# A change to a kernel

A Trainium2 kernel in raw Bass. Each change is traced through the code before it is run; then its result is given, and at the end why.

## The inputs

From the reference program:

~~~python
D_MODEL = 2048
BATCH = 1
SEQ = 128
DEPTH = 2
DEC_BATCH = 1
DEC_SEQ = 128
PAST_LEN = 128
GRID_W = 64
HEAD_DIM = 64
BLK = 128
A_HEADS = 8
A_KV_HEADS = 2
A_GROUP = A_HEADS // A_KV_HEADS
WIN = 128
DIFF_HEADS = 4
DIFF_V_DIM = 2 * HEAD_DIM
NA_HEADS = 8
NA_ROWS = 8
NA_COLS = 16
F_GROUPS = 4
F_GROUP_W = 128
N_BRANCH = 4
BR_W = A_HEADS * HEAD_DIM
IN_W = A_HEADS * HEAD_DIM + 2 * A_KV_HEADS * HEAD_DIM + 2 * DIFF_HEADS * 2 * HEAD_DIM + DIFF_HEADS * DIFF_V_DIM + 3 * NA_HEADS * HEAD_DIM + F_GROUPS * F_GROUP_W
N_GROUPS = 4
EXP_PER_GROUP = 4
N_EXPERTS = N_GROUPS * EXP_PER_GROUP
TOP_K = 2
D_EXPERT = 256
ROPE_BASE = 10000.0
EPS = 1e-6
NEG = -1e30
kernel_name = 'hybrid_diffusion_prefix_trunk_step'
F32 = jnp.float32
_drawn_inputs = setup_inputs
def setup_inputs(seed: int = 0) -> dict:
    key = jax.random.key(seed)
    ks = iter(jax.random.split(key, 40))
    def nrm(shape, scale=1.0):
        return jax.random.normal(next(ks), shape, F32) * scale
    D = D_MODEL
    return {
        'x_prompt': nrm((BATCH, SEQ, D)),
        'x_sample': nrm((DEC_BATCH, DEC_SEQ, D)),
        'cache_attn_k': nrm((DEC_BATCH, DEPTH, PAST_LEN, A_KV_HEADS, HEAD_DIM)),
        'cache_attn_v': nrm((DEC_BATCH, DEPTH, PAST_LEN, A_KV_HEADS, HEAD_DIM)),
        'cache_diff_k': nrm((DEC_BATCH, DEPTH, PAST_LEN, DIFF_HEADS, 2, HEAD_DIM)),
        'cache_diff_v': nrm((DEC_BATCH, DEPTH, PAST_LEN, DIFF_HEADS, DIFF_V_DIM)),
        'cache_na_k': nrm((DEC_BATCH, DEPTH, PAST_LEN, NA_HEADS, HEAD_DIM)),
        'cache_na_v': nrm((DEC_BATCH, DEPTH, PAST_LEN, NA_HEADS, HEAD_DIM)),
        'c': nrm((DEC_BATCH, D)),
        'c_ctx': nrm((D,)),
        'w_mod': nrm((DEPTH, D, 6 * D), D ** -0.5),
        'b_mod': nrm((DEPTH, 6 * D), 0.01),
        'norm1_g': 1.0 + nrm((DEPTH, D), 0.05),
        'w_in': nrm((DEPTH, D, IN_W), D ** -0.5),
        'attn_sink': nrm((DEPTH, A_HEADS)),
        'diff_lambda': nrm((DEPTH, 4, HEAD_DIM), 0.1),
        'diff_sub_g': 1.0 + nrm((DEPTH, DIFF_V_DIM), 0.05),
        'na_rpb': nrm((DEPTH, NA_HEADS, 2 * NA_ROWS - 1, 2 * NA_COLS - 1), 0.1),
        'w_branch': nrm((DEPTH, N_BRANCH, BR_W, D), BR_W ** -0.5),
        'w_gate': nrm((DEPTH, D, N_BRANCH * D), D ** -0.5),
        'b_gate': nrm((DEPTH, N_BRANCH * D), 0.01),
        'w_out': nrm((DEPTH, D, D), D ** -0.5),
        'norm2_g': 1.0 + nrm((DEPTH, D), 0.05),
        'w_router_group': nrm((DEPTH, D, N_GROUPS), D ** -0.5),
        'b_router_group': nrm((DEPTH, N_GROUPS), 0.01),
        'w_router_expert': nrm((DEPTH, D, N_EXPERTS), D ** -0.5),
        'b_router_expert': nrm((DEPTH, N_EXPERTS), 0.01),
        'w_exp_gate': nrm((DEPTH, N_EXPERTS, D, D_EXPERT), D ** -0.5),
        'w_exp_up': nrm((DEPTH, N_EXPERTS, D, D_EXPERT), D ** -0.5),
        'w_exp_down': nrm((DEPTH, N_EXPERTS, D_EXPERT, D), D_EXPERT ** -0.5),
        'final_g': 1.0 + nrm((D,), 0.05),
    }
def setup_inputs(seed=0):
    import zlib
    import numpy as np
    out = dict(_drawn_inputs(seed))
    spreads = {}
    factors = {'b_gate': 3.48,
     'b_router_group': 3.093,
     'attn_sink': 8.0,
     'na_rpb': 2.879,
     'b_router_expert': 3.01}
    for name, (base, spread) in spreads.items():
        noise = np.random.default_rng([zlib.crc32(name.encode()), seed]).standard_normal(out[name].shape)
        drawn = base * np.exp(spread * noise) if base else spread * noise
        out[name] = __import__('jax').numpy.asarray(drawn.astype(out[name].dtype))
    for name, factor in factors.items():
        out[name] = (out[name] * factor).astype(out[name].dtype)
    return out
~~~

## The kernel

This version passes the check below. Parts that the changes do not touch are left out, as marked.

~~~python
import math
from contextlib import ExitStack
import numpy as np
import concourse.bass as bass
from concourse import mybir
F32 = mybir.dt.float32
F32R = mybir.dt.float32r
U32 = mybir.dt.uint32
I32 = mybir.dt.int32
ALU = mybir.AluOpType
ACT = mybir.ActivationFunctionType
AX = mybir.AxisListType
P = 128
TILES = 2
PROMPT, SAMPLE = 0, 1
COLS = 512
# ... lines 17 to 27 left out
def need(engine, semaphore, count):
    if not (isinstance(count, int) and count <= 0):
        engine.wait_ge(semaphore, count)
class Cursor:
    def __init__(self):
        self.at = {}
        self.loop = None
        self.first = False
    def next(self, name):
        k = self.at.get(name, 0)
        self.at[name] = k + 1
        if self.loop is None:
            return k
        register, first, start, rates = self.loop
        return (register - first) * rates.get(name, 0) + k
    def done(self, name):
        k = self.next(name)
        self.at[name] -= 1
        return k
    def parity(self, name, slots):
        return self.at.get(name, 0) % slots
    def rounds(self, engine, count, body, left_out=None):
        start = dict(self.at)
        self.first = True
        body(0)
        self.first = False
        rates = {n: k - start.get(n, 0) for n, k in self.at.items()}
        for n, k in (left_out or {}).items():
            self.at.setdefault(n, 0)
            rates[n] = rates.get(n, 0) + k
        start = dict(self.at)
        if count == 1:
            return
        with engine.Fori(1, count) as i:
            self.loop = (i, 1, start, rates)
            body(i)
            self.loop = None
        for n, k in start.items():
            if self.at[n] != k:
                assert self.at[n] - k == rates[n]
                self.at[n] = k + rates[n] * (count - 1)
# ... lines 69 to 93 left out
    earlier = (t[:, None] < t[None, :]).astype(np.float32)
# ... lines 95 to 97 left out
    places, at = {}, 0
# ... lines 99 to 102 left out
def trunk(nc, io, places, sizes):
    D = io["x_prompt"].shape[2]
    DEPTH = io["attn_sink"].shape[0]
    NK = D // P
    NE, DE, IN_W = sizes
    NCH = D // COLS
    MODS = 6 * D // COLS
    UPC = NK // KB
    FIRST = 2 * D // COLS
    def mod_stage(l, stage):
        spans = {"fourier": [(l, MODS - 4, MODS - 3)], "attention": [(l, MODS - 3, MODS)]}
        if l + 1 < DEPTH:
            spans = {"fourier": [(l, MODS - 4, MODS - 2)], "attention": [(l, MODS - 2, MODS), (l + 1, 0, 4)],
                     "norm": [(l + 1, 4, FIRST)]}
        return [(m, c) for m, a, b in spans.get(stage, []) for c in range(a, b)]
# ... lines 118 to 120 left out
    STORES = 1 + 2 * NCH
# ... lines 122 to 125 left out
    IN_CHUNKS = IN_W // COLS
    IN_REST = IN_W - IN_CHUNKS * COLS
    GROUP_N = 4
    PER = NE // GROUP_N
    DOWN = GROUP_N * NCH
    LAYER_CHUNKS = IN_CHUNKS + 1 + (2 * 4 + NCH) * NCH + NE + DOWN
    EARLY = range(3, 3 + SPLIT_SLOTS * HALVES)
    W_OUT_SLOTS = {"unit": NCH} | {f"{n}{i}": NCH // RAW_SLOTS for n in ("in", "split") for i in range(RAW_SLOTS)}
    LAM = [0.8 - 0.6 * math.exp(-0.3 * l) for l in range(DEPTH)]
    with ExitStack() as ctx:
# ... lines 136 to 148 left out
        in_high = place("in_high", [P, NK, TILES, P], F32R)
# ... lines 150 to 166 left out
        hid_high = place("hid_high", [P, NE * 2, TILES, P], F32R, at=region)
        hid_low = place("hid_low", [P, NE * 2, TILES, P], F32R, at=region + 4 * NE * 2 * TILES * P)
# ... lines 169 to 172 left out
        normed = place("normed", [P, TILES, D], at=region + 4 * NE * 4 * TILES * P - 16384)
# ... lines 174 to 186 left out
        unsort = place("unsort", [P, GROUP_N, TILES, P], F32R, at=spot[0] - 4096)
# ... lines 188 to 201 left out
        spans = place("spans", [P, 2, NE], I32, at=spot[0] - 256)
# ... lines 203 to 207 left out
        sort_windows = place("sort_windows", [P, TILES, GROUP_N, P], at=region + 12288)
        by_token = place("by_token", [P, TILES, D], at=region + 16384)
        unsort_rest = place("unsort_rest", [P, TILES, P], F32R, at=region + 4 * NE * 4 * TILES * P)
# ... lines 211 to 237 left out
        banks = [ctx.enter_context(nc.psum_tensor(f"bank{i}", [P, 512], F32)) for i in range(8)]
        turn_banks, mod_bank = banks[5:7], banks[7]
        back_banks = (turn_banks, (banks[4], mod_bank))
# ... lines 241 to 250 left out
        hid_turned, hid_high_ready, hid_stored = sem("hid_turned"), sem("hid_high_ready"), sem("hid_stored")
# ... lines 252 to 276 left out
        sort_summed, slots_high, slots_low = sem("sort_summed"), sem("slots_high"), sem("slots_low")
        slots_kept = sem("slots_kept")
        windows_ready, window_high, window_low = sem("windows_ready"), sem("window_high"), sem("window_low")
        out_sorted_high, out_back, added = sem("out_sorted_high"), sem("out_back"), sem("added")
# ... lines 281 to 310 left out
        def _(sp):
# ... lines 312 to 347 left out
            for l in range(DEPTH):
# ... lines 349 to 366 left out
                def w_in_pair(i):
                    for h in range(2):
# ... lines 369 to 376 left out
                        if h == 0 and at.first:
                            need(sp, added, NCH * l)
# ... lines 379 to 382 left out
                at.rounds(sp, IN_CHUNKS // 2, w_in_pair)
# ... lines 384 to 386 left out
                def mixers():
                    beside = mod_stage(l, "fourier") + mod_stage(l, "attention")
                    load_mods(beside[:1])
                    sp.wait_ge(chunk_read, LAYER_CHUNKS * l + IN_CHUNKS + 1)
# ... lines 391 to 396 left out
                def gates(n):
                    for b in range(4):
                        for j in range(UPC):
                            load(unit("w_gate", (n + (l * 4 + b) * NCH) * UPC + j))
# ... lines 401 to 417 left out
                        load(unit("w_branch", n + (l * 4 + b) * NCH))
# ... lines 419 to 426 left out
                def gate_mod(n, e):
                    load_dense([z[:, :, :] for z in gate_mod_w], l * MODS + GATE_MODS + NCH * (e // UPC) + n, e % UPC)
                def w_out(quarter):
                    for m in range(NCH):
                        load(unit("w_out", (m + l * NCH) * UPC + quarter))
                at.rounds(sp, NCH, gates, W_OUT_SLOTS)
                w_out(NCH - 1)
# ... lines 434 to 443 left out
                def experts(i):
                    for h in range(2):
                        for j in range(UPC):
# ... lines 447 to 449 left out
                            sp.dma_start(raw_w[:, slot, :, :], unit("w_exp_gate_up", (i * 2 + h + l * NE) * UPC + j)).then_inc(raw_in[slot], 16)
                        if h == 0 and at.first:
                            routing()
                at.rounds(sp, NE // 2, experts)
                def down(n):
                    for j in range(NE * DE // P // KB):
                        load(unit("w_exp_down", (n + l * NCH) * (NE * DE // P // KB) + j))
                at.rounds(sp, NCH, down)
            sp.wait_ge(added, NCH * DEPTH - 2)
# ... lines 459 to 467 left out
        def _(act):
# ... lines 469 to 506 left out
            def modulate_quarter(l, g):
                act.wait_ge(scales_ready, KB * l + g + 1)
                for t in range(TILES):
# ... lines 510 to 512 left out
                    for k in range(KB):
                        kk = g * KB + k
                        done = act.activation(full[:, t, k * P:(k + 1) * P], turn_banks[t][:, k * P:(k + 1) * P], ACT.Identity,
# ... lines 516 to 518 left out
                    act.activation(in_high[:, g * KB:(g + 1) * KB, t, :],
# ... lines 520 to 525 left out
            for l in range(DEPTH):
# ... lines 527 to 533 left out
                def copy_proj(col, width, after):
                    at.next("chunk")
# ... lines 536 to 545 left out
                at.at["chunk"] = at.at.get("chunk", 0) - 1
                mods_done()
                def w_in_pair(i):
                    for h in range(2):
# ... lines 550 to 553 left out
                        if h or not at.first:
                            copy_proj.pair = (l * LAYER_CHUNKS + h + 1) % 2
                            copy_proj((i * 2 + h - 1) * COLS, COLS, 2)
                        else:
                            at.next("chunk")
# ... lines 559 to 562 left out
                at.rounds(act, IN_CHUNKS // 2, w_in_pair)
                split_high(IN_REST)
                split_high(IN_REST)
                copy_proj.pair = (l * LAYER_CHUNKS + 1) % 2
# ... lines 567 to 569 left out
                copy_proj.pair = l * LAYER_CHUNKS % 2
# ... lines 571 to 588 left out
                def copy_qk(j):
# ... lines 590 to 592 left out
                    for i in range(TURNS[j]):
                        n = min(4, n_blocks(b, t) - 4 * i)
                        act.wait_ge(qk_turned, at.next("qk") + 1)
                        act.activation(qk_t[:, j % 2, 4 * i:4 * i + n, :],
                                       turn_banks[i % 2][:, 0:n * P].rearrange("p (k n) -> p k n", n=P), ACT.Copy,
                                       scale=HD ** -0.5 if i == 0 else 1.0).then_inc(qk_ready, 1)
                def exps(G):
# ... lines 600 to 606 left out
                    for r in range(4):
                        bank, c = score_row(G, r, t)
                        k = 4 * (G % 2) + r
                        done = act.activation(e_buf[:, G % 2, r * w:(r + 1) * w], bank[:, c:c + w], ACT.Exp,
                                              bias=neg_top[:, k:k + 1], accum_out=esum[:, k:k + 1])
                    done.then_inc(exp_ready, 1)
                def copy_p(G):
# ... lines 614 to 617 left out
                    for h in range((n + 3) // 4):
                        m = min(4, n - 4 * h)
                        copied = act.activation(p_t[:, 4 * h:4 * h + m, :],
                                                turn_banks[h][:, 0:m * P].rearrange("p (k n) -> p k n", n=P), ACT.Copy)
# ... lines 622 to 654 left out
                def gate_pair(b):
                    return (l * LAYER_CHUNKS + IN_CHUNKS + 1 + 2 * b) % 2
                def sigmoids(b, after, done_s, width=COLS):
                    act.wait_ge(unit_used, (at.done("unit") - after) * HALVES)
                    need(act, chunk_read, at.done("chunk") - 1)
# ... lines 660 to 662 left out
                def copy_rows():
                    act.wait_ge(rows_turned, l + 1)
                    act.activation(row_t[:, :], turn_banks[0][0:2 * TILES * NK, 0:P], ACT.Copy).then_inc(rows_copied, 1)
                    act.wait_ge(rows_copied, l + 1)
                    act.dma_start(rows_dram[l].rearrange("a (q n) -> (a q) n", n=P), row_t[:, :]).then_inc(rows_out, 16)
                def gates(n):
                    for b in range(4):
# ... lines 670 to 681 left out
                        at.next("chunk")
# ... lines 683 to 686 left out
                        at.next("chunk")
                        if b == 1 and not at.first:
                            w_out_splits()
                def merged_copies():
                    for t in range(TILES):
                        act.wait_ge(merged_turned, at.next("merged") + 1)
                        act.activation(merged_t_high[:, :, t, :], turn_banks[t][:, :].rearrange("p (k n) -> p k n", n=P), ACT.Copy).then_inc(merged_high, 1)
                def w_out_splits():
                    for m in range(NCH):
                        split_high()
                        at.next("chunk")
                at.rounds(act, NCH, gates, W_OUT_SLOTS | {"chunk": NCH, "merged": TILES})
# ... lines 699 to 703 left out
                at.at["chunk"] += NCH
                for part in range(3):
                    act.wait_ge(chunk_read, at.done("chunk") - 2 + part)
# ... lines 707 to 731 left out
                def unsort_copies():
                    act.wait_ge(unsort_turned, l + 1)
                    for h in range(2):
                        act.activation(unsort[:, 2 * h:2 * h + 2, :, :].rearrange("p g t n -> p (g t n)"), turn_banks[h][:, :], ACT.Copy).then_inc(unsort_ready, 1)
                    act.activation(unsort_rest[:, :, :].rearrange("p t n -> p (t n)"), mod_bank[:, 0:TILES * P], ACT.Copy).then_inc(unsort_ready, 1)
                def gate_values(pair, after):
                    act.wait_ge(unit_used, (at.done("unit") - after) * HALVES)
                    need(act, chunk_read, at.done("chunk") - 1)
                    for t in range(TILES):
                        done = act.activation(sig[:, t, 0:DE], banks[2 * pair + t][:, 0:DE], ACT.Silu)
                    done.then_inc(gate_ready, 1)
                def hid_copy(e):
                    act.wait_ge(hid_turned, at.next("hid") + 1)
                    act.activation(hid_high[:, :, :, :].rearrange("p k t n -> p (k t n)")[:, bass.ds(e * 512, 512)],
                                   turn_banks[hid_copy.bank][:, :], ACT.Copy).then_inc(hid_high_ready, 1)
# ... lines 747 to 752 left out
                def experts(g):
                    first = None if at.first else act.value_load(spans[0:1, 0, bass.ds(g * PER, 1)], min_val=0, max_val=P)
                    for h in range(PER):
                        later = h or not at.first
                        for j in range(UPC):
# ... lines 758 to 766 left out
                            if j == 1 and later:
                                gate_values((l * LAYER_CHUNKS + LAYER_CHUNKS - DOWN + h + 1) % 2, 2)
                        hid_copy.bank = (h + 1) % 2
                        if later:
                            hid_copy(g * PER + (h - 1))
                        else:
                            at.next("hid")
                        at.next("chunk")
                at.at["unit"] -= SPLIT_SLOTS
                for i in range(SPLIT_SLOTS):
                    at.at[f"in{(at.at['unit'] + i) % RAW_SLOTS}"] -= 1
                for name, n in (("hid", 1), ("window", UPC)):
# ... lines 779 to 787 stand in the diff
                    act.wait_ge(unit_used, (at.done("unit") - after) * HALVES)
                    need(act, out_back, n)
                    for t in range(TILES):
                        done = act.activation(sorted_high[:, t, :], banks[2 * pair + t][:, :], ACT.Copy)
                    done.then_inc(out_sorted_high, 1)
                def down_pair(i):
                    for h in range(2):
                        for g in range(GROUP_N):
                            split_high()
                            split_high()
                            if h or g or not at.first:
# ... lines 799 to 807 stand in the diff
                    sum_squares(part)
            act.wait_ge(root_ready, 2 * DEPTH + 1)
            for h in range(2):
                cols = slice(h * D // 2, (h + 1) * D // 2)
                act.wait_ge(gain_applied, 1)
                act.activation(gained[:, SAMPLE, cols], gained[:, SAMPLE, cols], ACT.Copy,
                               scale=rstd[:, SAMPLE:SAMPLE + 1]).then_inc(sample_scaled, 1)
        @block.vector
        def _(dve):
# ... lines 817 to 892 left out
            def low_quarter(l, g):
                for t in range(TILES):
                    dve.wait_ge(norm_high, 2 * KB * l + TILES * g + t + 1)
                    dst = slice(g * KB, (g + 1) * KB)
                    dve.tensor_tensor(in_low[:, dst, t, :], full[:, t, :].rearrange("p (k n) -> p k n", n=P),
                                      in_high[:, dst, t, :].bitcast(F32), ALU.subtract).then_inc(norm_low, 1)
            def norm2(l, mod_units=0):
# ... lines 900 to 907 left out
                for i in range(2 * KB):
# ... lines 909 to 912 left out
                    for k in range(KB):
                        kk = g * KB + k
                        done = dve.tensor_scalar(by_token_t[:, kk, t, :], turn_banks[i % 2][:, k * P:(k + 1) * P],
# ... lines 916 to 942 left out
            for l in range(DEPTH):
# ... lines 944 to 948 left out
                def w_in_pair(i):
                    unit_rows(i)
                    for d in range(DENSE):
                        slot = at.parity("dense", 2)
                        def products(k):
# ... lines 954 to 962 left out
                        split_low(beside=products)
                        if l and at.first and d < 2:
                            low_quarter(l, 2 * d + 1)
                        split_low(beside=lambda h: products(HALVES + h))
                    at.next("chunk")
                    at.next("chunk")
                at.rounds(dve, IN_CHUNKS // 2, w_in_pair)
                for j in range(UPC):
                    split_low(IN_REST)
                at.next("chunk")
                dve.wait_ge(chunk_read, LAYER_CHUNKS * l + IN_CHUNKS + 1)
# ... lines 974 to 1008 left out
                dense_store(l, IN_MODS, DENSE, turn_banks[0][:, 0:8 * DENSE])
# ... lines 1010 to 1017 left out
                def tops(G):
# ... lines 1019 to 1021 left out
                    for h in range(2):
                        bank, _ = score_row(G, h, t)
                        dve.tensor_reduce(top[:, k + h:k + 4:2], bank[:, 0:2 * w].rearrange("p (r n) -> p r n", n=w), AX.X, ALU.max)
# ... lines 1025 to 1084 left out
                def merge(pair, b, n, after):
                    at.next("chunk")
                    dve.drain()
                    dve.wait_ge(chunk_read, at.next("chunk"))
# ... lines 1089 to 1099 left out
                def proj_pair(b):
                    return (l * LAYER_CHUNKS + IN_CHUNKS + 2 + 2 * b) % 2
                dve.memset(bg_raw[:, :], 0.0).then_inc(bg_clear, 1)
                def add_to_x(m, after):
                    at.next("chunk")
                    pair = (l * LAYER_CHUNKS + IN_CHUNKS + 1 + m) % 2
# ... lines 1106 to 1112 left out
                def merged_rest():
                    for t in range(TILES):
                        dve.wait_ge(merged_high, at.next("merged") + 1)
                        dve.tensor_tensor(merged_t_low[:, :, t, :], turn_banks[t][:, :].rearrange("p (k n) -> p k n", n=P),
                                          merged_t_high[:, :, t, :].bitcast(F32), ALU.subtract).then_inc(merged_low, 1)
                def unit_products(e, u):
                    c, j = e // UPC, e % UPC
                    slot = e % 2
                    def products(h):
# ... lines 1122 to 1130 left out
                    return products
                def gate_mod_store(c, n):
                    dense_store(l, GATE_MODS + NCH * c + n, 1, mod_bank[:, 8 * c:8 * c + 8])
                def gates(n):
                    r = at.next("bg")
                    for b in range(4):
                        later = b or not at.first
                        for j in range(UPC):
# ... lines 1139 to 1148 left out
                            if b == 2 and j < 2 and not at.first:
                                add_to_x(NCH - 2 + j, 2)
# ... lines 1151 to 1169 left out
                at.at["chunk"] = LAYER_CHUNKS * l + IN_CHUNKS + 1
                at.rounds(dve, NCH, gates, {n: k for n, k in W_OUT_SLOTS.items() if n == "unit"} | {"chunk": NCH + 2, "merged": TILES, "dense_store": 1})
                split_low()
                split_low()
                merge(proj_pair(3), 3, NCH - 1, 2)
                merged_rest()
                gate_mod_store(1, NCH - 1)
# ... lines 1177 to 1222 left out
                count, one_window, first = ranks[:, 96:100], ranks[:, 100:104], ranks[:, 104:108]
# ... lines 1224 to 1229 left out
                dve.tensor_tensor(place_in, before, ends[:, 0:4].unsqueeze(1).broadcast_to([P, TILES, GROUP_N]), ALU.add)
                dve.tensor_tensor(count, ends[:, 1:5], ends[:, 0:4], ALU.subtract)
                dve.drain()
                dve.tensor_tensor(same, place_in, groups_of[:, :, 0:4], ALU.mult)
                dve.tensor_scalar(one_window, count, float(P), None, ALU.is_le)
# ... lines 1235 to 1241 left out
                for i, v in enumerate((first, count)):
                    done = dve.tensor_copy(spans[:, i, :].rearrange("p (g e) -> p g e", g=GROUP_N),
                                           v.unsqueeze(2).broadcast_to([P, GROUP_N, PER]))
                done.then_inc(sort_ready, 1)
                dve.tensor_tensor(in_window, rank.unsqueeze(2).broadcast_to([P, TILES, GROUP_N]),
                                  first.unsqueeze(1).broadcast_to([P, TILES, GROUP_N]), ALU.subtract)
# ... lines 1248 to 1262 left out
                for t in range(TILES):
                    for g in range(GROUP_N):
                        done = dve.tensor_scalar(sort_windows[:, t, g, :], numbers[:, 0:P], in_window[:, t, g:g + 1], None, ALU.is_equal)
                done.then_inc(windows_ready, 1)
                for _ in range(2 * KB):
                    mod_step(len(mod_stage(l, "turn back")) * UPC // (2 * KB))
                mod_step(0)
                for q in range(NK // 2):
                    dve.wait_ge(slots_kept, NK // 2 * l + q + 1)
                    src = banks[2 + q % 2][:, :].rearrange("p (k n) -> p k n", k=2)[:, :, 0:P]
                    dve.tensor_tensor(win_low[:, 2 * q:2 * q + 2, :], src, win_high[:, 2 * q:2 * q + 2, :].bitcast(F32), ALU.subtract).then_inc(slots_low, 1)
                    if q in EARLY:
                        split_early((q - EARLY[0]) % HALVES)
                def comb_copy():
                    dve.wait_ge(comb_sorted, l + 1)
                    dve.tensor_copy(comb[:, :, :].rearrange("p t e -> p (t e)"), banks[4][:, 0:TILES * NE])
                    dve.drain()
                def hidden(pair, e):
                    n = at.next("hidden")
                    dve.wait_ge(gate_ready, n + 1)
                    need(dve, hid_turned, n)
                    for t in range(TILES):
                        done = dve.scalar_tensor_tensor(prod[:, t, DE:2 * DE], banks[2 * pair + t][:, DE:2 * DE], comb[:, t, bass.ds(e, 1)],
                                                        sig[:, t, 0:DE], ALU.mult, ALU.mult)
                    done.then_inc(chunk_read, 1)
                def hid_rest(e, bank):
                    dve.wait_ge(hid_high_ready, at.next("hid") + 1)
                    cols = bass.ds(e * 512, 512)
                    dve.tensor_tensor(hid_low[:, :, :, :].rearrange("p k t n -> p (k t n)")[:, cols], turn_banks[bank][:, :],
                                      hid_high[:, :, :, :].rearrange("p k t n -> p (k t n)")[:, cols].bitcast(F32),
                                      ALU.subtract).then_inc(hid_stored, 1)
                first_pair = (l * LAYER_CHUNKS + LAYER_CHUNKS - DOWN) % 2
# ... lines 1295 to 1301 left out
                def experts(g):
                    first = None if at.first else dve.value_load(spans[0:1, 0, bass.ds(g * PER, 1)], min_val=0, max_val=P)
                    for h in range(PER):
                        later = h or not at.first
                        for j in range(UPC):
# ... lines 1307 to 1314 left out
                            if j == 1:
                                if later:
                                    hidden((first_pair + h + 1) % 2, g * PER + (h - 1))
                                else:
                                    at.next("hidden")
                        if later:
                            hid_rest(g * PER + (h - 1), (h + 1) % 2)
                        else:
                            at.next("hid")
                for name, n in (("hidden", 1), ("hid", 1), ("window", UPC), ("unit", SPLIT_SLOTS)):
# ... lines 1325 to 1332 stand in the diff
                    need(dve, out_back, n)
                    for t in range(TILES):
                        done = dve.tensor_tensor(sorted_low[:, t, :], banks[2 * pair + t][:, :], sorted_high[:, t, :].bitcast(F32), ALU.subtract)
                    done.then_inc(chunk_read, 1)
                def apply_gain(cols):
                    dve.drain()
                    for t in range(TILES):
                        done = dve.tensor_tensor(gained[:, t, cols], x[:, t, cols], final_gain[:, cols], ALU.mult)
                    return done
                def add_back(n, out):
                    dve.drain()
                    dve.wait_ge(out_back, at.next("add_back") * GROUP_N + GROUP_N)
# ... lines 1345 to 1348 left out
                    dve.tensor_tensor(x[:, :, cols], x[:, :, cols], prod[:, :, :], ALU.add).then_inc(added, 1)
                def down_pair(i):
                    for h in range(2):
                        for g in range(GROUP_N):
                            split_low()
                            split_low()
                            if h or g or not at.first:
# ... lines 1356 to 1361 stand in the diff
                                else:
                                    at.next("add_back")
# ... lines 1364 to 1370 stand in the diff
                sorted_rest((first_pair + 1) % 2)
                if l == DEPTH - 1:
                    apply_gain(slice(2 * COLS, 3 * COLS))
                add_back(NCH - 1, back_banks[1])
            apply_gain(slice(3 * COLS, D)).then_inc(gain_applied, 1)
            root_mean_square()
            for h in range(2):
# ... lines 1378 to 1380 left out
        def _(pe):
            at = Cursor()
            def chunk(highs, lows, first_block, blocks, width=COLS, bias=None, before=None):
                pair = at.parity("chunk", 2)
                need(pe, chunk_read, at.next("chunk") - 1)
# ... lines 1386 to 1406 left out
            def mod_units(units):
                for _ in range(units):
# ... lines 1409 to 1428 left out
            def dense_sums(out, acc, chunks, count):
                need(pe, dense_stored, at.next("dense_sum") - 1)
                pe.wait_ge(dense_used, count)
                for d in chunks:
                    for k in range(4):
                        for w in range(2):
                            i = (d * 4 + k) * 2 + w
                            done = pe.matmul(out[:, i:i + 1], acc[:, d, w, k * P:(k + 1) * P], one, start=True, stop=True)
# ... lines 1437 to 1442 stand in the diff
                    done = pe.matmul(banks[4][:, t * 32:t * 32 + 20], by_token_t[:, k, t, :], router_raw[:, k, :], start=k == 0, stop=k == NK - 1)
                return done
            def turn_quarter(l, g):
                for t in range(TILES):
                    i = 2 * KB * l + TILES * g + t
                    pe.wait_ge(quarter_scaled, i + 1)
                    need(pe, quarter_full, i - 1)
                    for k in range(KB):
                        done = turn(turn_banks[t], k * P, normed[:, t, (g * KB + k) * P:(g * KB + k + 1) * P])
                    done.then_inc(quarter_turned, 1)
            def norm2(mods=0):
                for i in range(2 * KB):
# ... lines 1455 to 1459 left out
                    for k in range(KB):
                        done = turn(turn_banks[i % 2], k * P, normed[:, t, (g * KB + k) * P:(g * KB + k + 1) * P])
# ... lines 1462 to 1466 left out
                route_logits(2 * KB - 2)
                pe.wait_ge(norm_full, at.done("norm_group"))
                route_logits(2 * KB - 1).then_inc(routed, 1)
            pe.wait_ge(start_in, 16 * (3 + DEPTH + 2 * DEPTH))
            turn(mod_bank, 0, normed[0:2 * NK, 0, 0:P], 2 * NK)
            for l in range(DEPTH):
# ... lines 1473 to 1489 stand in the diff
                        turn_quarter(l, j + 1)
                    pe.wait_ge(norm_low, 2 * KB * l + TILES * (j + 1))
                def w_in_pair(i):
                    for h in range(2):
                        chunk(in_high, in_low, 0, NK, before=before_unit if at.first and h == 0 else None)
                at.rounds(pe, IN_CHUNKS // 2, w_in_pair)
                chunk(in_high, in_low, 0, NK, IN_REST)
                dense_sums(turn_banks[0], in_mod_acc, range(DENSE), DENSE_LAYER * l + DENSE_IN)
                at.at["dense_done"] = DENSE_LAYER * l + DENSE_IN
                pe.wait_ge(chunk_read, LAYER_CHUNKS * l + IN_CHUNKS + 1)
# ... lines 1500 to 1512 left out
                def turn_qk(j):
# ... lines 1514 to 1533 left out
                    for i in range(TURNS[j]):
                        need(pe, qk_ready, at.next("qk") - (i > 0))
                        for k, src in enumerate(srcs[4 * i:4 * i + 4]):
                            done = turn(turn_banks[i % 2], k * P, src)
                        done.then_inc(qk_turned, 1)
                def scores(G):
# ... lines 1540 to 1543 left out
                    for r, (q, k, half, head) in enumerate(heads(b, g)):
                        rows = slice(half * HD, (half + 1) * HD)
                        bank, c = score_row(G, r, t)
                        new, old = 4 + k, 4 + k_blocks(b) + k
                        for i, kb in enumerate((old, new) if t == SAMPLE else (new,)):
                            biased = b == "C" and t == SAMPLE and kb == new
                            out = bank[:, c + i * P:c + (i + 1) * P]
# ... lines 1551 to 1554 left out
                def turn_weights(G):
# ... lines 1556 to 1562 left out
                    for r in rows:
                        for i in range(keys(t)):
                            c = r * w + i * P
                            done = turn(turn_banks[n // 4], n % 4 * P, e_buf[:, G % 2, c:c + P])
# ... lines 1567 to 1616 left out
                def turn_rows():
                    pe.wait_ge(row_cols_ready, l + 1)
                    pe.transpose(turn_banks[0][0:2 * TILES * NK, 0:P], row_cols[:, :, :, :].rearrange("p a w k -> p (a w k)"),
# ... lines 1620 to 1625 left out
                def turn_merged():
                    pe.wait_ge(rows_copied, l + 1)
                    for t in range(TILES):
                        at.next("merged")
                        for k in range(KB):
                            done = turn(turn_banks[t], k * P, merged[:, t, k * P:(k + 1) * P])
                        done.then_inc(merged_turned, 1)
                def w_out():
                    pe.wait_ge(merged_low, at.done("merged"))
                    for m in range(NCH):
                        chunk(merged_t_high, merged_t_low, 0, KB)
                def gates(n):
                    for b in range(4):
                        chunk(in_high, in_low, 0, NK, bias=lambda pair: gate_bias(pair, b))
                        if b == 0 and not at.first:
                            pe.wait_ge(chunk_read, at.done("chunk") - 1)
# ... lines 1642 to 1646 left out
                            dense_sums(mod_bank, gate_mod_acc, (0,), at.done("dense_done"))
                        chunk(br_high, br_low, 4 * b, KB)
                        if b == 1 and not at.first:
                            w_out()
                        if b % 2:
                            for _ in range(UPC):
                                used = at.next("dense_done") + 1
# ... lines 1654 to 1664 stand in the diff
                    t, g = i % 2, i // 2
                    need(pe, back_copied, 2 * KB * l + i - 1)
                    for k in range(KB):
                        done = turn(banks[i % 2], k * P, by_token_t[:, g * KB + k, t, :])
                    done.then_inc(back_turned, 1)
                for i in range(2):
                    turn_back(i)
# ... lines 1672 to 1689 left out
                pe.wait_ge(sort_ready, l + 1)
                pe.wait_ge(back_copied, 2 * KB * (l + 1))
                for q in range(NK // 2):
                    need(pe, slots_low, NK // 2 * l + q - 1)
                    for k in range(2):
                        for t in range(TILES):
                            kk = 2 * q + k
# ... lines 1697 to 1704 stand in the diff
                    for g in range(GROUP_N):
                        for t in range(TILES):
                            pe.matmul(banks[4][:, g * PER:(g + 1) * PER], sort_windows[:, t, g, :], comb[:, t, g * PER:(g + 1) * PER], start=t == 0, stop=t == 1)
                    for t in range(TILES):
                        done = pe.matmul(banks[4][:, NE:2 * NE], sort[:, t, P:2 * P], comb[:, t, :], start=t == 0, stop=t == 1)
                    done.then_inc(comb_sorted, 1)
                    for g in range(GROUP_N):
                        for t in range(TILES):
                            turn(turn_banks[g // 2], (g % 2 * TILES + t) * P, sort_windows[:, t, g, :])
# ... lines 1714 to 1716 left out
                def of_windows(count, body):
                    start = dict(at.at)
                    def own(*windows):
                        at.at = dict(start)
                        body(windows)
                    with pe.If(count <= P):
                        own(0)
                    with pe.Else():
                        own(0, 1)
                def hid_turn(bank, half):
                    n = at.next("hid")
                    pe.wait_ge(chunk_read, at.done("chunk") - half)
                    need(pe, hid_stored, n - 1)
                    for k in range(2):
# ... lines 1731 to 1737 stand in the diff
                        if j == 2 and turned_bank is not None:
# ... lines 1739 to 1744 stand in the diff
                        at.next("unit")
                        u = at.next(f"split{slot}")
                        for k in range(KB):
                            if k % HALF == 0:
                                pe.wait_ge(low_ready[slot], u * HALVES + k // HALF + 1)
                            kk = j * KB + k
                            high, low = high_w[:, part, k, :], low_w[:, part, k, :]
                            out = banks[2 * pair][:, :]
                            pe.matmul(out, win_high[:, kk, :], high, start=kk == 0, stop=False)
                            pe.matmul(out, win_high[:, kk, :], low, start=False, stop=False)
                            done = pe.matmul(out, win_low[:, kk, :], high, start=False, stop=kk == NK - 1)
                            if 1 in windows:
                                out, rest = banks[2 * pair + 1][:, :], by_slot[:, kk, P:2 * P]
                                pe.matmul(out, rest, high.bitcast(F32), start=kk == 0, stop=False)
                                done = pe.matmul(out, rest, low.bitcast(F32), start=False, stop=kk == NK - 1)
                            if k % HALF == HALF - 1:
                                done.then_inc(unit_used, 1)
                def experts(g):
                    for h in range(PER):
                        count = pe.value_load(spans[0:1, 1, bass.ds(g * PER + h, 1)], min_val=0, max_val=2 * P)
                        turned = (h + 1) % 2 if h or not at.first else None
                        if turned is None:
                            at.next("hid")
# ... lines 1768 to 1781 stand in the diff
                        at.next("unit")
                        u = at.next(f"split{slot}")
                        for k in range(KB):
                            if k % HALF == 0:
                                pe.wait_ge(low_ready[slot], u * HALVES + k // HALF + 1)
                            kk = unit * KB + k
                            first, last = unit == 2 * g and k == 0, unit == 2 * g + 1 and k == KB - 1
                            for z in windows:
                                out = banks[2 * pair + z][:, :]
                                pe.matmul(out, hid_high[:, kk, z, :], high_w[:, part, k, :], start=first, stop=False)
                                pe.matmul(out, hid_high[:, kk, z, :], low_w[:, part, k, :], start=False, stop=False)
                                done = pe.matmul(out, hid_low[:, kk, z, :], high_w[:, part, k, :], start=False, stop=last)
                            if k % HALF == HALF - 1:
                                done.then_inc(unit_used, 1)
                def back_products(out, g, windows):
                    order = windows if g == 0 else windows[::-1]
                    for t in range(TILES):
                        for n, z in enumerate(order):
                            rows = unsort_rest[:, t, :] if z else unsort[:, g, t, :]
                            pe.matmul(out[t][:, :], rows, sorted_high[:, z, :], start=g == 0 and n == 0, stop=False)
                            done = pe.matmul(out[t][:, :], rows, sorted_low[:, z, :], start=False,
                                             stop=g == GROUP_N - 1 and n == len(order) - 1)
                    done.then_inc(out_back, 1)
                def back(out, g, sorted_chunks):
                    pe.wait_ge(chunk_read, sorted_chunks)
                    if g == 0:
                        need(pe, added, at.next("back") - 1)
                    of_windows(counts[g], lambda windows: back_products(out, g, windows))
                def down_pair(i):
                    for h in range(2):
                        for g in range(GROUP_N):
# ... lines 1813 to 1821 stand in the diff
            def norm_root(n):
                pool.wait_ge(mean_ready, n + 1)
                pool.tensor_tensor(rstd, sum_sq, minus_half[:, 0:TILES], ALU.pow).then_inc(root_ready, 1)
            pool.memset(minus_half, -0.5)
            pool.drain()
            norm_root(0)
# ... lines 1828 to 1875 left out
~~~

## The check

Each version is built for the chip and then run in the instruction-level simulator with its race detector on. The run must end, and the outputs must be finite and agree with the reference within bounds. A version can fail by a data race, a semaphore race, a deadlock, NaN or inf, wrong values, a read of memory that it has not written, or a refusal by the build. The simulator fills memory that was never written with NaN and refuses most reads of bytes that still belong to an earlier tile.

## Change 1, to the kernel above

~~~diff
--- before.py
+++ after.py
@@ -779,9 +779,6 @@
                     at.at[name] = at.at.get(name, 0) - n
                 act.wait_ge(sort_ready, l + 1)
                 at.rounds(act, GROUP_N, experts)
-                gate_values((l * LAYER_CHUNKS + LAYER_CHUNKS - DOWN + 1) % 2, 0)
-                hid_copy.bank = 1
-                hid_copy(NE - 1)
                 first_pair = (l * LAYER_CHUNKS + LAYER_CHUNKS - DOWN) % 2
                 def sorted_out(pair, after):
                     n = at.next("sorted_out")
@@ -799,9 +796,12 @@
                                 sorted_out((first_pair + g + 1) % 2, 2)
                             else:
                                 at.next("sorted_out")
+                                gate_values((first_pair + 1) % 2, 2)
+                                hid_copy.bank = 1
+                                hid_copy(NE - 1)
                             at.next("chunk")
                 at.at["sorted_out"] = at.at.get("sorted_out", 0) - 1
-                at.rounds(act, NCH // 2, down_pair)
+                at.rounds(act, NCH // 2, down_pair, {"hid": -1})
                 sorted_out((first_pair + 1) % 2, 0)
                 for part in range(3):
                     act.wait_ge(added, NCH * l + NCH - 2 + part)
@@ -1325,8 +1325,6 @@
                     at.at[name] = at.at.get(name, 0) - n
                 dve.drain()
                 at.rounds(dve, GROUP_N, experts)
-                hidden((first_pair + 1) % 2, NE - 1)
-                hid_rest(NE - 1, 1)
                 def sorted_rest(pair):
                     n = at.next("sorted_rest")
                     dve.wait_ge(out_sorted_high, n + 1)
@@ -1356,6 +1354,8 @@
                                 sorted_rest((first_pair + g + 1) % 2)
                             else:
                                 at.next("sorted_rest")
+                                hidden((first_pair + 1) % 2, NE - 1)
+                                hid_rest(NE - 1, 1)
                             if g == 2:
                                 if h or not at.first:
                                     add_back(i * 2 + (h - 1), back_banks[(h + 1) % 2])
@@ -1364,7 +1364,7 @@
                 dve.wait_ge(rows_in, 16 * 2 * (l + 1))
                 for name in ("sorted_rest", "add_back"):
                     at.at[name] = at.at.get(name, 0) - 1
-                at.rounds(dve, NCH // 2, down_pair)
+                at.rounds(dve, NCH // 2, down_pair, {"hid": -1, "hidden": -1})
                 if l == DEPTH - 1:
                     dve.wait_ge(final_in, 16)
                     apply_gain(slice(0, 2 * COLS))
@@ -1437,6 +1437,9 @@
                 done.then_inc(dense_summed, 1)
             def turn(bank, col, src, width=P):
                 return pe.transpose(bank[:, col:col + width], src, ident[0:src.shape[0], 0:src.shape[0]])
+            def keep_clock(bank, operand, products):
+                for _ in range(products):
+                    pe.matmul(bank[:, :], operand[:, 0:P], operand, start=True, stop=True)
             def route_logits(i):
                 t, g = i // KB, i % KB
                 for k in range(g * KB, (g + 1) * KB):
@@ -1473,17 +1476,17 @@
                 turn(mod_bank, 32 + l * MODS * 4, normed[0:MODS * 4, 0, (1 + l) * P:(2 + l) * P], MODS * 4)
             turn(mod_bank, 224, normed[0:4 * NK, 0, 3 * P:4 * P], 4 * NK).then_inc(start_turned, 1)
             pe.wait_ge(cond_ready, 1)
-            turn_quarter(0, 0)
             for g in range(KB):
                 mod_units(UPC)
                 mod_turn()
-                if g:
-                    turn_quarter(0, g)
+                turn_quarter(0, g)
                 mod_units(UPC)
                 mod_turn()
             pe.wait_ge(pick_ready, 1)
             for l in range(DEPTH):
                 if l:
+                    pe.wait_ge(added, NCH * l - 1)
+                    keep_clock(turn_banks[0], hid_low[:, 0:2, :, :].rearrange("p k t n -> p (k t n)"), 20)
                     turn_quarter(l, 0)
                 def before_unit(j):
                     if l and j + 1 < KB:
@@ -1654,11 +1657,13 @@
                         if b == 3:
                             dense_sums(mod_bank, gate_mod_acc, (1,), used)
                 at.rounds(pe, NCH, gates, {n: k for n, k in W_OUT_SLOTS.items() if n[:2] != "in"} | {"chunk": NCH, "merged": TILES})
+                keep_clock(turn_banks[0], in_high[:, 0:2, :, :].rearrange("p k t n -> p (k t n)"), 12)
                 pe.wait_ge(chunk_read, at.done("chunk"))
                 turn_merged()
                 w_out()
                 pe.wait_ge(dense_stored, STORES * (l + 1))
                 pe.wait_ge(router_in, 32 * (l + 1))
+                keep_clock(turn_banks[0], in_high[:, 0:2, :, :].rearrange("p k t n -> p (k t n)"), 24)
                 norm2(len(mod_stage(l, "norm")) * UPC // (2 * KB))
                 mod_step(0)
                 def turn_back(i):
@@ -1697,8 +1702,8 @@
                             done = pe.matmul(banks[2 + q % 2][:, k * 2 * P:(k + 1) * 2 * P], by_token[:, t, kk * P:(kk + 1) * P], sort[:, t, :],
                                              start=t == 0, stop=t == 1)
                     done.then_inc(sort_summed, 1)
-                counts = [pe.value_load(spans[0:1, 1, g * PER:g * PER + 1], min_val=0, max_val=2 * P) for g in range(GROUP_N)]
-                pe.wait_ge(slots_low, NK // 2 * (l + 1))
+                    if q == 1:
+                        counts = [pe.value_load(spans[0:1, 1, g * PER:g * PER + 1], min_val=0, max_val=2 * P) for g in range(GROUP_N)]
                 def sort_outputs():
                     pe.wait_ge(comb_ready, l + 1)
                     pe.wait_ge(windows_ready, l + 1)
@@ -1731,7 +1736,7 @@
                         for t in range(TILES):
                             done = turn(turn_banks[bank], (k * 2 + t) * P, prod[:, t, DE + k * P:DE + (k + 1) * P])
                     done.then_inc(hid_turned, 1)
-                def expert_chunk(turned_bank, piece, windows):
+                def expert_chunk(turned_bank, piece, windows, sorting=False):
                     pair = at.parity("chunk", 2)
                     need(pe, chunk_read, at.next("chunk") - 1)
                     for j in range(UPC):
@@ -1739,6 +1744,8 @@
                             if at.first:
                                 pe.wait_ge(unsort_ready, 3 * (l + 1))
                             hid_turn(turned_bank, 1)
+                        if sorting:
+                            pe.wait_ge(slots_low, NK // 2 * l + 2 * j + 2)
                         if piece is not None:
                             pe.wait_ge(window_low, piece + j)
                         part, slot = at.parity("unit", SPLIT_SLOTS), at.parity("unit", RAW_SLOTS)
@@ -1768,14 +1775,12 @@
                         piece = at.next("window") * UPC + 1 if h == 0 else None
                         if at.first:
                             piece = None
-                        of_windows(count, lambda windows: expert_chunk(turned, piece, windows))
+                        of_windows(count, lambda windows: expert_chunk(turned, piece, windows, at.first and h == 0))
                         if at.first and h == 0:
                             sort_outputs()
                 for name in ("hid", "window"):
                     at.at[name] = at.at.get(name, 0) - 1
                 at.rounds(pe, GROUP_N, experts)
-                hid_turn(1, 0)
-                pe.wait_ge(hid_stored, at.done("hid"))
                 def down_units(pair, g, windows):
                     for unit in (2 * g, 2 * g + 1):
                         part, slot = at.parity("unit", SPLIT_SLOTS), at.parity("unit", RAW_SLOTS)
@@ -1813,9 +1818,14 @@
                             pair = at.parity("chunk", 2)
                             need(pe, chunk_read, at.next("chunk") - 1)
                             of_windows(counts[g], lambda windows: down_units(pair, g, windows))
+                            if at.first and h == 0 and g == 0:
+                                hid_turn(1, 1)
+                            if at.first and h == 0 and g == 1:
+                                pe.wait_ge(hid_stored, at.done("hid"))
                             if g or h or not at.first:
                                 back(back_banks[h if g else (h + 1) % 2], (g - 1) % GROUP_N, at.done("chunk") - 1)
-                at.rounds(pe, NCH // 2, down_pair)
+                at.rounds(pe, NCH // 2, down_pair, {"hid": -1})
+                keep_clock(banks[2 * (at.done("chunk") % 2)], hid_high[:, 0:2, :, :].rearrange("p k t n -> p (k t n)"), 9)
                 back(back_banks[1], GROUP_N - 1, at.done("chunk"))
         @block.gpsimd
         def _(pool):
~~~

### Trace

1. The hunks in order.
 - ACT: `gate_values`, `hid_copy(NE - 1)` move from after `experts` into the first `down_pair` trip; left_out becomes `{"hid": -1}`.
 - DVE: `hidden`, `hid_rest(NE - 1, 1)` move likewise; left_out `{"hid": -1, "hidden": -1}`.
 - PE: new `keep_clock`, matmuls of an F32R operand into a bank that nothing reads back.
 - PE start: `turn_quarter(0, 0)` moves behind the first `mod_units`/`mod_turn`.
 - PE, layer start: wait `added >= NCH * l - 1`, then 20 products from `hid_low` into turn_banks[0].
 - PE after `gates`: 12, then 24 products from `in_high` into turn_banks[0].
 - PE sort: `counts` loads move into q == 1; the wait `slots_low >= NK // 2 * (l + 1)` goes.
 - PE experts: a `sorting` flag adds per-unit `slots_low` waits to expert 0.
 - PE down: the last `hid_turn` and the `hid_stored` wait move into the first trip; 9 products go into banks[2 * parity] at the end.

2. Cursor counts of the moved ACT and DVE code. In the first trip `hid` advances by 1, and the left_out -1 makes its rate 0. The later body has `at.first` False, so `hid` is not touched there, and the assert runs only for names that changed. `hidden` on DVE is treated the same way. The counters close.

3. Could the last expert's chain deadlock in the down stage? NCH = 4, NE = 16, DOWN = 16. IN_W = 4352, so IN_CHUNKS = 8 with 256 left over, and LAYER_CHUNKS = 8 + 1 + 48 + 16 + 16 = 89. In layer 0, expert 15 is chunk 72 and the first down chunk is 73. PE needs `chunk_read >= 72` for chunk 73, which expert 14 supplies. ACT splits two units, then `gate_values(.., 2)` asks for all units but the last two, which are expert 15's and earlier. DVE's `hidden` brings chunk_read to 73. PE's `hid_turn(1, 1)` waits `done("chunk") - 1` = 74 - 1 = 73. The chain moves forward.

4. Does any down chunk read hidden rows too early? g = 0 uses units 0 and 1, so kk 0 to 7, experts 0 to 3; g = 1 uses experts 4 to 7. The previous `hid_turn`, for expert 14, already needed `hid_stored` through expert 12 of that layer. `pe.wait_ge(hid_stored, at.done("hid"))` after g = 1 precedes g = 2 and 3. That wait also comes before `back` writes turn_banks[0:2], so turn_banks[1] has been read by then.

5. Operands of `keep_clock`. Each is [P, 512] F32R, stationary 128 columns, output [128, 512] fp32, one bank: legal. `hid_low[:, 0:2]` is 2048 B at region + 65536, clear of `normed` at region + 114688. turn_banks[0] at layer start: back_banks[0] served output chunks 0 and 2, and `added >= 4l - 1` covers the read of chunk 2. What else overlays that region early in layer 1 is not shown.

6. The two uses of `in_high`. In the last `gates` trip `w_out` waits `merged_low >= at.done("merged")`, so both readers of turn_banks[0] have finished; the 12 products follow. The final `w_out` does the same before the 24. The turns of norm2 follow on the same engine, and the Trainium skill's TensorE page states that MATMULs complete in program order, so consumers of those turns come after these reads.

7. The 9 products at the end: the bank is that of parity `done("chunk") % 2`, the pair after the last chunk. Chunk 88 of layer 0 has pair 0, and the next is 89, pair 1. `back` for g = 2 already waited `at.done("chunk") - 1` = 88, meaning chunk 87 in pair 1 was read. Its bank is free.

8. `turn_quarter(0, 0)`: ACT's use of the first quarter starts at `act.wait_ge(scales_ready, KB * l + g + 1)`, which needs the modulation anyway. The full order of the other engines is left out, so no cycle can be shown there.

9. `counts` at q == 1: `sort_ready` was waited before the loop, and DVE increments it after writing both rows of `spans`. That is ordered.

10. Does the finer wait cover the operands of expert 0? Unit j reads kk = 4j to 4j + 3, which sums q = 2j and 2j + 1 feed; `slots_low >= 8l + 2j + 2` says both subtractions are done. For `win_high` and `win_low` this is exact.

11. What else did the removed wait protect? The sums write `banks[2 + q % 2]`, and DVE reads that bank: `src = banks[2 + q % 2]`, then increments `slots_low`. q = 6 sits in bank 2 and q = 7 in bank 3. PE's own guard inside the loop is `need(pe, slots_low, NK // 2 * l + q - 1)`, so at q = 7 only `slots_low >= 6` is known, which is reads of q = 0 to 5. The reads of q = 6 and 7 were covered by the removed `slots_low >= 8`.

12. Which banks does expert 0 write? Its chunk is 89 - 32 = 57 in layer 0, odd, so pair = 1 and `out = banks[2 * pair]` is bank 2, with bank 3 for a second window. ACT's `gate_values((l * LAYER_CHUNKS + LAYER_CHUNKS - DOWN + h + 1) % 2, 2)` at h = 1 gives (73 + 2) % 2 = 1, which confirms pair 1 for expert 0. In layer 1 it is chunk 146, pair 0, with no clash.

13. Is there another wait between q = 7 and the first product of expert 0? `chunk_read` must reach 56, which earlier chunks supply. `piece` is None and `turned` is None. For j = 0, `slots_low >= 2` is already past. `low_ready[slot]` needs the first half of the first unit; DVE's `split_early` handles half 0 at q = EARLY[0] = 3, before its q = 6 read. `value_load` and the If read only `spans`. So nothing orders DVE's read of bank 2 for q = 6 before `pe.matmul(out, win_high[:, kk, :], high, start=kk == 0, ...)` into bank 2. The same goes for ACT's work on that sum. Waits at j = 3 reach 8, but only after units 0 to 2 have written the bank.

14. Consequence: the PSUM page of the Trainium skill says a TensorE write and a VectorE access to one bank and quadrant at once collide. Here they also overlap in bytes, and on an early write `win_low` of q = 6 would be wrong.

15. The remaining moves close or rest on unseen lines. The fault in layer 0 is a missing order rather than a matter of input, since bank 2 is written for either window count. The forecast is that the race detector reports PE's first expert products against the reads of the last slot sums.

Verdict before the run: it fails with a data race (chance of passing: 6 in 100).

### Result

The version failed with a data race.

~~~text
PsumBankConflict: PSUM bank conflict (core 0): PE WRITE(bank2) and the earlier Activation READ(bank2) both use PSUM bank 2, partitions 0-31, and nothing orders them: the earlier instruction is Activation instruction #523 and engine PE is only synchronized with Activation instructions through #520.
Prior Instruction I-2992 : ACT Activation out=[dt.float32@by_slot_56_set+3072:[[4096, 128], [1, 512]]] in=[dt.float32@bank2_set:[[512, 128], [1, 512]], 0, 1, 0] func=ActivationFunctionType.Copy  update:S[slots_kept]++1
Current Instruction I-13250 :  PE Matmult wait:S[low_ready0]>=67 out=[dt.float32@bank2_set:[[512, 128], [1, 512]]] in=[dt.float32r@high_w_50_set:[[4096, 128], [1, 512]], dt.float32r@win_high_58_set:[[2048, 128], [1, 128]]] start_tensor_calc=True stop_tensor_calc=False tile_size=(128, 128) tile_position=(0, 0) 
~~~

## Trying a fix

Steps 11 to 13 found this: `low_ready0` at 67 marks expert 0's first unit, and ACT #523 is likely the q = 6 copy, beyond #520. Before the first product, pair 1 needs `slots_low` at 7 for bank 2, and 8 when a second window writes bank 3.

~~~diff
--- before.py
+++ after.py
@@ -1746,5 +1746,5 @@
                             hid_turn(turned_bank, 1)
                         if sorting:
-                            pe.wait_ge(slots_low, NK // 2 * l + 2 * j + 2)
+                            pe.wait_ge(slots_low, NK // 2 * l + max(2 * j + 2, (6 + len(windows)) * pair))
                         if piece is not None:
                             pe.wait_ge(window_low, piece + j)
~~~

DVE subtracts q only after `slots_kept` reaches q + 1, so a `slots_low` wait covers both the ACT and the DVE read. One window waits for q = 6 and two for q = 7, while pair 0 keeps the finer waits. The sums never wait on the experts, so no cycle arises. The risk is a hidden second fault: the operands of `keep_clock` in layer 1 may overlap buffers on unseen lines, and the moved last expert could race there. Chance of passing: 77 in 100.

The patched version passed the check.

The run confirms that PE's wait for 7 or 8 orders expert 0 behind the slot reads; the patched version was not run on a chip. "likely the q = 6 copy" rested on left-out lines, but the printed `by_slot` offset settles it: 3072 / 512 = 6. This cures the fault. In layer 0 it gives up the overlap of expert 0's first units with the reads of q = 6, and with two windows also with those of q = 7; layer 1, pair 0, keeps the finer waits.

## Why change 1 failed

The rule is from the Trainium skill's PSUM page: a TensorE write and a ScalarE read of one bank and quadrant must be ordered. Before the change the stage-wide `slots_low` wait did that, through DVE's own wait on `slots_kept`. The page says that such a collision raises an error and mostly gives the reader wrong data, so a run on a chip can go wrong whenever the two overlap; not run.

The trace in hindsight. The forecast before the first run was right. Step 11 decided it by asking what else the removed wait protected, step 12 placed expert 0 on bank 2, and step 13 showed that no wait in between reaches q = 6. Step 13 followed DVE's read and gave ACT's in a clause; the message names ACT's, which comes first because DVE waits on `slots_kept`.

Recounted: step 5 gives two false addresses. With NE = 16, `4 * NE * 2 * TILES * P` is 32768, so `hid_low` starts at region + 32768, not 65536, and `normed` starts at region + 65536 - 16384 = 49152, not 114688. The 2048 B still lie clear of `normed`, so that conclusion stands.

Steps 5 and 8 rest partly on left-out lines, as they say. The patched version keeps the `keep_clock` products, the moved `turn_quarter`, the early `counts`, the moved last-expert work and the per-unit waits. It passed, so the doubts of steps 2 to 10 are settled for this check.

To carry over. When one wait for a whole stage is split into waits per operand piece, check also which PSUM banks the old wait kept from being overwritten, using the bank parity of the next writer's first chunk.
